# A change to a kernel

A Trainium2 kernel in Tile. Each change is traced through the code before it is run; then its result is given, and at the end why.

## The inputs

From the reference program:

~~~python
D_MODEL = 1024
BATCH = 1
SEQ = 256
DEPTH = 2
N_META = 16
BLOCK_Q = 128
HEAD_DIM = 128
FOX_HEADS = 4
SB_HEADS = 4
FOX_WIDTH = FOX_HEADS * HEAD_DIM
SB_WIDTH = SB_HEADS * HEAD_DIM
LRU_WIDTH = 512
LRU_BLOCKS = 8
LRU_BLOCK_DIM = LRU_WIDTH // LRU_BLOCKS
LRU_C = 8.0
CONV_WIDTH = 4
N_BRANCH = 3
D_FF = 2816
N_EXPERTS = 8
TOP_K = 2
D_FF_EXPERT = 3584
N_DENSE = (DEPTH + 1) // 2
N_MOE = DEPTH // 2
RMS_EPS = 1e-6
NEG = -1e30
SPLIT_SIZES = (3 * FOX_WIDTH, FOX_HEADS, 3 * SB_WIDTH, LRU_WIDTH, LRU_WIDTH, N_BRANCH * D_MODEL)
IN_COLS = 3 * FOX_WIDTH + FOX_HEADS + 3 * SB_WIDTH + 2 * LRU_WIDTH + N_BRANCH * D_MODEL
kernel_name = 'hybrid_fox_stickbreak_rglru_moe'
_drawn_inputs = setup_inputs
def setup_inputs(seed: int = 0) -> dict:
    key = jax.random.key(seed)
    ks = iter(jax.random.split(key, 40))
    f32 = jnp.float32
    def nrm(shape, scale):
        return jax.random.normal(next(ks), shape, f32) * scale
    u = jax.random.uniform(next(ks), (DEPTH, LRU_WIDTH), f32, 0.9, 0.999)
    a_base = u ** (1.0 / LRU_C)
    lru_lambda = jnp.log(a_base) - jnp.log1p(-a_base)
    return {
        'x': nrm((BATCH, SEQ, D_MODEL), 1.0),
        'meta_tokens': nrm((N_META, D_MODEL), 1.0),
        'g_mix': 1.0 + nrm((DEPTH, D_MODEL), 0.02),
        'w_in': nrm((DEPTH, D_MODEL, IN_COLS), D_MODEL ** -0.5),
        'b_forget': 3.0 + nrm((DEPTH, FOX_HEADS), 0.5),
        'b_gate': nrm((DEPTH, N_BRANCH * D_MODEL), 0.02),
        'conv_w': nrm((DEPTH, CONV_WIDTH, LRU_WIDTH), CONV_WIDTH ** -0.5),
        'conv_b': nrm((DEPTH, LRU_WIDTH), 0.02),
        'lru_wa': nrm((DEPTH, LRU_BLOCKS, LRU_BLOCK_DIM, LRU_BLOCK_DIM), LRU_BLOCK_DIM ** -0.5),
        'lru_ba': nrm((DEPTH, LRU_WIDTH), 0.02),
        'lru_wx': nrm((DEPTH, LRU_BLOCKS, LRU_BLOCK_DIM, LRU_BLOCK_DIM), LRU_BLOCK_DIM ** -0.5),
        'lru_bx': nrm((DEPTH, LRU_WIDTH), 0.02),
        'lru_lambda': lru_lambda,
        'w_fox_o': nrm((DEPTH, FOX_WIDTH, D_MODEL), FOX_WIDTH ** -0.5),
        'w_sb_o': nrm((DEPTH, SB_WIDTH, D_MODEL), SB_WIDTH ** -0.5),
        'w_lru_o': nrm((DEPTH, LRU_WIDTH, D_MODEL), LRU_WIDTH ** -0.5),
        'w_out': nrm((DEPTH, D_MODEL, D_MODEL), D_MODEL ** -0.5),
        'g_ffn': 1.0 + nrm((DEPTH, D_MODEL), 0.02),
        'ffn_w_gate': nrm((N_DENSE, D_MODEL, D_FF), D_MODEL ** -0.5),
        'ffn_w_up': nrm((N_DENSE, D_MODEL, D_FF), D_MODEL ** -0.5),
        'ffn_w_down': nrm((N_DENSE, D_FF, D_MODEL), D_FF ** -0.5),
        'router_w': nrm((N_MOE, D_MODEL, N_EXPERTS), D_MODEL ** -0.5),
        'moe_w_gate': nrm((N_MOE, N_EXPERTS, D_MODEL, D_FF_EXPERT), D_MODEL ** -0.5),
        'moe_w_up': nrm((N_MOE, N_EXPERTS, D_MODEL, D_FF_EXPERT), D_MODEL ** -0.5),
        'moe_w_down': nrm((N_MOE, N_EXPERTS, D_FF_EXPERT, D_MODEL), D_FF_EXPERT ** -0.5),
        'g_final': 1.0 + nrm((D_MODEL,), 0.02),
    }
def setup_inputs(seed=0):
    import zlib
    import numpy as np
    out = dict(_drawn_inputs(seed))
    spreads = {}
    factors = {'b_gate': 2.87, 'lru_ba': 12.923, 'lru_bx': 7.556, 'g_final': 7.935}
    for name, (base, spread) in spreads.items():
        noise = np.random.default_rng([zlib.crc32(name.encode()), seed]).standard_normal(out[name].shape)
        drawn = base * np.exp(spread * noise) if base else spread * noise
        out[name] = __import__('jax').numpy.asarray(drawn.astype(out[name].dtype))
    for name, factor in factors.items():
        out[name] = (out[name] * factor).astype(out[name].dtype)
    return out
~~~

## The kernel

This version passes the check below. Parts that the changes do not touch are left out, as marked.

~~~python
import math
from contextlib import ExitStack
import concourse.bass as bass
import concourse.tile as tile
from concourse import mybir
F32 = mybir.dt.float32
F32R = mybir.dt.float32r
BF16 = mybir.dt.bfloat16
I32 = mybir.dt.int32
AF = mybir.ActivationFunctionType
OP = mybir.AluOpType
AX = mybir.AxisListType
PSUM = bass.MemoryType.PSUM
P = 128
D = 1024
KD = D // P
N_META = 16
SEQ = 256
T = N_META + SEQ
DEPTH = 2
HEADS = 4
LT = 4
CONV = 4
FT = 22
NEXP = 8
FE = 3584
FJ = FE // 512
EPS = 1e-6
# ... lines 29 to 36 stand in the diff
ALLBIG = "B" * 8
PAIRS = ((0, 1), (2, 3), (4, 5), (6, 7))
UNIT = 2048
HALF = 1024
# ... lines 41 to 46 stand in the diff
        for j in range(FJ):
            seq.append(("gu", e, j))
            if j:
                seq.append(("d", e, j - 1))
        seq.append(("d", e, FJ - 1))
    return seq
_PCOLS = [
    ("g_mix", DEPTH * 8), ("g_ffn", DEPTH * 8), ("b_gate", DEPTH * 24), ("conv_w", DEPTH * 16),
# ... lines 55 to 63 left out
QT = ((0, 16, 416), (16, 128, 272), (144, 128, 0))
class Stream:
    def __init__(self, nc, w, raws, hl, nhl, first, last):
        self.nc, self.w = nc, w
        self.ring = list(raws)
        self.at = 0
        self.hl, self.nhl = hl, nhl
        self.next_dma, self.end = first, last
        self.next_hi = self.next_lo = 2 * first
# ... lines 73 to 79 stand in the diff
        self.ring = self.ring[self.at:] + self.ring[:self.at] + list(makers)
        self.at = len(self.ring) - n
        for _ in range(n):
            self.dma()
    def once(self, maker):
        self.apart.add(self.next_dma)
        self.dma(maker=maker)
# ... lines 87 to 101 left out
    def spare(self):
        self.ring = self.ring[self.at:] + self.ring[:self.at]
        self.at = 0
        return self.ring.pop(0)()
    def release(self, u):
        self.used.add(u)
        while self.oldest in self.used:
            self.used.remove(self.oldest)
            if self.oldest not in self.apart:
                self.dma()
            self.oldest += 1
    def high(self):
# ... lines 114 to 120 stand in the diff
        hi = self.hl.tile([P, HALF], F32R, name="whi", bufs=self.nhl + 1)
        self.nc.scalar.activation(hi, src, AF.Copy)
        self.halves[h] = [hi, src]
# ... lines 124 to 130 stand in the diff
            return
        hi, src = self.halves[h]
        lo = self.hl.tile([P, HALF], F32R, name="wlo", bufs=self.nhl)
        self.nc.vector.tensor_tensor(lo, src, hi.bitcast(F32), op=OP.subtract)
        self.halves[h] = (hi, lo)
        self.next_lo += 1
        if h % 2:
            del self.units[h // 2]
            self.release(h // 2)
    def ahead(self, n):
        while self.next_hi < min(self.cur + n + 1, 2 * self.end):
            self.high()
        while self.next_lo < min(self.cur + n, 2 * self.end):
            self.low()
# ... lines 145 to 151 stand in the diff
    def block(self, width):
        if self.pos % HALF == 0:
            self.advance()
        o = self.pos % HALF
        self.pos += width
        return tuple(x if x is None else x[:, o:o + width] for x in self.halves[self.cur])
def build(tc, nc, A, out, dbg=None):
    ctx = ExitStack()
    with ctx:
        ctx.enter_context(tc.manual_schedule())
        _build(ctx, tc, nc, A, out, dbg or {})
# ... lines 163 to 169 stand in the diff
    rawp = ctx.enter_context(tc.tile_pool(name="rawp", bufs=NRAW))
    hlp = ctx.enter_context(tc.tile_pool(name="hlp", bufs=NHL))
    psum = ctx.enter_context(tc.tile_pool(name="psum", bufs=1, space=PSUM))
    dense = ExitStack()
    late = ctx.enter_context(tc.tile_pool(name="late", bufs=1, side="right"))
    def late_tile(nm):
        return late.tile([P, KD, T], F32R, name=nm)
    def late_unit(nm):
        return lambda: late_tile(nm).rearrange("p c t -> p (c t)")[:, :UNIT].bitcast(F32)
    dn = dense.enter_context(tc.tile_pool(name="dn", bufs=1, side="right"))
    BANKS = {"acc": 3, "s": 2, "t": 2, "o": 1, "bt": 2}
    turn = [0, ("acc", "s", "t", "acc", "s", "t", "acc")]
    def wide():
        turn[0] += 1
        return bank(turn[1][turn[0] % len(turn[1])])
    def bank(tag):
        return psum.tile([P, 512], F32, name=tag, bufs=BANKS[tag])
# ... lines 187 to 192 left out
    st = Stream(nc, w, units_of(rawp, NRAW), hlp, NHL, 0, dbg.get("units", UNITS))
# ... lines 194 to 198 left out
    def pp(name, layer, n, j=0):
        o, c = POFF[name]
        per = c // DEPTH
        return par[:, o + layer * per + j:o + layer * per + j + n]
# ... lines 203 to 210 left out
    ident = const.tile([P, P], F32, name="ident")
    G.memset(ident, 0.0)
    G.affine_select(ident, ident, pattern=[[-1, P]], compare_op=OP.not_equal, fill=1.0, base=0,
                    channel_multiplier=1)
    identr = const.tile([HEADS, HEADS], F32R, name="identr")
    G.tensor_copy(identr, ident[:HEADS, :HEADS])
    def mm3(ps, wh, wl, xh, xl, start, stop):
        PE.matmul(ps, lhsT=wh, rhs=xh, start=start, stop=False)
        PE.matmul(ps, lhsT=wh, rhs=xl, start=False, stop=False)
        PE.matmul(ps, lhsT=wl, rhs=xh, start=False, stop=stop)
    def split_to(hi, lo, src):
        S.activation(hi, src, AF.Copy)
        V.tensor_tensor(lo, src, hi.bitcast(F32), op=OP.subtract)
    def log1p_a(x, a, b):
        V.tensor_scalar(a, x, 2.0, None, op0=OP.add)
        V.reciprocal(a, a)
        G.tensor_tensor(a, x, a, op=OP.mult)
        G.tensor_tensor(b, a, a, op=OP.mult)
# ... lines 229 to 253 left out
        S.activation(tm[0], tm[0], AF.Exp, scale=-1.0)
# ... lines 255 to 260 left out
        V.tensor_tensor(tm[0], tm[0], tm[3], op=OP.add)
        V.tensor_scalar(c8[:, 0], tm[0], -8.0, None, op0=OP.mult)
        V.tensor_scalar(c8[:, 1], tm[0], 8.0, None, op0=OP.mult)
    class Norm:
# ... lines 265 to 267 left out
            self.room = late_tile("lt").bitcast(F32)
            self.sq = self.room[:, 0, :]
            self.h, self.l = [], []
            self.xs = [late_tile("xh"), late_tile("xl")]
        def split(self, c, hi=S):
            g = pp(self.g, self.layer, 1, c)
            a, b = (x[:, c, :] for x in self.xs)
            if hi is S:
                S.activation(a, hT[c], AF.Copy, scale=g)
            else:
                hi.tensor_scalar(a, hT[c], g, None, op0=OP.mult)
            V.scalar_tensor_tensor(b, hT[c], g, a.bitcast(F32), op0=OP.mult, op1=OP.subtract)
            self.h.append(a)
            self.l.append(b)
        def square(self, c):
            sq = self.room[:, c, :]
# ... lines 284 to 293 left out
    def gemm(x, n, a, kn, t0=0):
        for k in range(kn):
            wh, wl = st.block(P)
# ... lines 297 to 301 left out
    def mixer(layer, nm, head_start, tile_done):
# ... lines 303 to 305 left out
        mxa, mx, at = ExitStack(), ExitStack(), ExitStack()
        with mxa:
            wa = mxa.enter_context(tc.tile_pool(name=f"mixa{layer}", bufs=2, side="right"))
            lk = mx.enter_context(tc.tile_pool(name=f"lru{layer}", bufs=1, side="right"))
            wk = at.enter_context(tc.tile_pool(name=f"att{layer}", bufs=2, side="right"))
# ... lines 311 to 318 left out
            for t0, nq, c0 in QT:
# ... lines 320 to 323 left out
                G.affine_select(m, m, pattern=[[1, nk]], compare_op=OP.is_gt, fill=NEG, base=1 - nq,
                                channel_multiplier=1)
# ... lines 326 to 346 left out
            count = {"heads": 2 * HEADS, "lru": LT}
# ... lines 348 to 360 left out
            def forget():
# ... lines 362 to 390 left out
                for n, (j, x) in enumerate(parts):
                    t0, nj, _ = QT[j]
# ... lines 393 to 403 left out
            def head(kind, h, q, k, v, aoh, aol):
# ... lines 405 to 485 left out
                for t0, nq, c0 in qts:
                    nk = t0 + nq
                    base = 0 if fox else T - nk
                    for i in range(3):
# ... lines 490 to 497 left out
                        else:
                            dst = p1[:n, 256:384]
# ... lines 500 to 515 left out
            def lru(xp, xg, dst):
                u = lk.tile([P, LT, T], F32, name="lu")
                for c in range(LT):
                    cw = [pp("conv_w", layer, 1, j * LT + c) for j in range(CONV)]
# ... lines 520 to 551 left out
                for c in range(LT):
                    cc = layer * LT + c
                    S.activation(sg[:, c, :], r[:, c, :], AF.Tanh, scale=c8[:, 1, cc:cc + 1])
                yield
                for c in range(LT):
                    cc = layer * LT + c
# ... lines 558 to 578 left out
            lt_ = late_tile("lt")
# ... lines 580 to 617 left out
            xg = lk.tile([P, LT, T], F32, name="lxg")
# ... lines 619 to 629 left out
            mg_ = late_tile("mg").bitcast(F32)
            mg = [mg_[:, c, :] for c in range(KD)]
            mp_ = Pair([], [])
            def merged(c, step):
                if step == 0:
                    b_, i_ = ("fox", "sb")[c // HEADS], c % HEADS
                    mp_.h.append(wa.tile([P, T], F32R, name=f"{b_}h{i_}", bufs=1))
                    mp_.l.append(wa.tile([P, T], F32R, name=f"{b_}l{i_}", bufs=1))
# ... lines 638 to 640 left out
            for bi, b in enumerate(("sb", "fox", "lru")):
# ... lines 642 to 653 left out
                src = Pair([x[0] for x in ao[b]], [x[1] for x in ao[b]])
                acc = wide if b == "lru" else spare
# ... lines 656 to 695 left out
    def ffn(nm, head_start, tile_done):
        fx = ExitStack()
        with fx:
            wk = fx.enter_context(tc.tile_pool(name="ffn", bufs=2, side="right"))
            hid = Pair([], [])
            rstd = None
            held = None
            def hidden(step):
# ... lines 704 to 706 left out
                if step == 0:
                    hid.h.append(wk.tile([P, T], F32R, name=f"hh{f}", bufs=1))
                    hid.l.append(wk.tile([P, T], F32R, name=f"hl{f}", bufs=1))
# ... lines 710 to 758 left out
    em = {}
    def after_heads():
        em["rawb"] = ctx.enter_context(tc.tile_pool(name="rawb", bufs=NRAWB))
        st.more(*units_of(em["rawb"], NRAWB))
    def before_last():
        me = em["pool"] = ctx.enter_context(tc.tile_pool(name="moe_early", bufs=1))
        for n_ in ("nh", "nl"):
            em[n_] = me.tile([P, 2, D], F32R, name=n_)
        em["sqs"] = me.tile([P, 256], F32, name="sqs")
        em["ssq8"] = me.tile([P, 2, 4], F32, name="ssq8")
        em["s3"] = me.tile([P, 2], F32, name="s3")
        tri = me.tile([P, P], BF16, name="tri")
# ... lines 771 to 777 stand in the diff
        G.tensor_copy(oneb, ones)
# ... lines 779 to 787 stand in the diff
        o, c = POFF["router"]
        V.tensor_tensor(rg, par[:, o:o + c].rearrange("p (k e) -> p k e", e=NEXP),
                        pp("g_ffn", 1, 8)[:, :, None].to_broadcast([P, KD, NEXP]), op=OP.mult)
        turn[1] = ("acc", "s")
    def by_tokens(c):
        if c == 0:
            em["lg"] = [bank("t") for _ in range(2)]
        if c % 2 == 0:
            em["tp"] = bank("o")
        p = em["tp"].rearrange("p (t c f) -> p t c f", t=2, c=2)
        tok = [hT[c][:, N_META + t * P:N_META + (t + 1) * P] for t in range(2)]
        for t in range(2):
            PE.matmul(em["lg"][t][:, :NEXP], lhsT=tok[t], rhs=em["rg"][:, c, :], start=c == 0, stop=c == KD - 1)
# ... lines 801 to 809 left out
        V.tensor_tensor(em["nl"][:, :, d], em["tp"].rearrange("p (t f) -> p t f", t=2),
                        em["nh"][:, :, d].bitcast(F32), op=OP.subtract)
# ... lines 812 to 820 left out
    h1, d1 = mk("g_ffn", 0)
# ... lines 822 to 824 left out
        ffn(h1["n"], h1["s"][1], d2)
    if not dbg.get("stop"):
        mixer(1, h2["n"], h2["s"][1], last_done)
    if dbg.get("dump"):
        for c in range(KD):
            nc.sync.dma_start(out[:, c * T:(c + 1) * T], hT[c])
        dense.close()
# ... lines 832 to 841 stand in the diff
            G.tensor_tensor(acc[t][d], em["nh"][:, t, cs].bitcast(F32), em["nl"][:, t, cs].bitcast(F32), op=OP.add)
    residual(0)
    more = units_of(ctx.enter_context(tc.tile_pool(name="rawc", bufs=NRAWC)), NRAWC)
    st.more(*more)
    XG = {}
    me = em["pool"]
    L = me.tile([P, 2, NEXP], F32, name="L")
# ... lines 849 to 855 stand in the diff
    V.tensor_tensor(gt, Lj, Le, op=OP.is_gt)
    V.tensor_tensor(eq, Lj, Le, op=OP.is_equal)
    V.tensor_tensor(eq, eq, lower[:, None].to_broadcast(big), op=OP.mult)
    V.tensor_tensor(gt, gt, eq, op=OP.add)
    sel = me.tile([P, 2, NEXP], F32, name="sel")
    selb = me.tile([P, 2, NEXP], BF16, name="selb")
    V.tensor_reduce(sel, gt, axis=AX.X, op=OP.add)
    V.tensor_scalar(selb, sel, 2.0, None, op0=OP.is_lt)
    V.tensor_scalar(sel, sel, 2.0, None, op0=OP.is_lt)
    keep_clock(8, em["nh"][:, 0, :512], 64)
    pp_ = bank("acc")
    PE.matmul(pp_[:, 0:8], lhsT=tri, rhs=selb[:, 0, :], start=True, stop=True)
    PE.matmul(pp_[:, 8:16], lhsT=oneb, rhs=selb[:, 0, :], start=True, stop=False)
    PE.matmul(pp_[:, 8:16], lhsT=tri, rhs=selb[:, 1, :], start=False, stop=True)
    PE.matmul(pp_[:, 16:24], lhsT=oneb, rhs=selb[:, 0, :], start=True, stop=False)
    PE.matmul(pp_[:, 16:24], lhsT=oneb, rhs=selb[:, 1, :], start=False, stop=True)
    keep_clock(8, em["nh"][:, 0, :512], 32)
    s3 = em["s3"]
    V.tensor_reduce(s3, em["ssq8"][:, :, :3], axis=AX.X, op=OP.add)
# ... lines 875 to 959 stand in the diff
    S.activation(mx_, eps.to_broadcast([P, 2]), AF.Exp)
    posr = me.tile([P, 2, NEXP], F32, name="posr")
    combr = me.tile([P, 2, NEXP], F32, name="combr")
    V.tensor_copy(posr[:, :, 0], pos[:, :, 0])
    fast = Run(KINDS, GROUPS, posr, combr)
    fast.onehot(0)
    low_part(KD - 1)
    residual(1)
    V.reciprocal(ssq, ssq)
    for t in range(2):
        V.tensor_scalar(L[:, t, :], L[:, t, :], ssq[:, t:t + 1], None, op0=OP.mult)
    V.tensor_reduce(mx_, L, axis=AX.X, op=OP.max)
    V.tensor_tensor(comb, L, mx_[:, :, None].to_broadcast([P, 2, NEXP]), op=OP.subtract)
    st.advance()
    S.activation(comb, comb, AF.Exp)
    for c2 in range(4):
# ... lines 976 to 982 stand in the diff
    V.tensor_tensor(comb, comb, mx_[:, :, None].to_broadcast([P, 2, NEXP]), op=OP.mult)
    ranks = em["ranks"]
    for q, r in enumerate(RANKS):
        G.memset(ranks[:, q:q + 1], float(r))
    pair_ = [em["sqs"][:, i * 64:(i + 1) * 64].rearrange("p (a b) -> p a b", a=NEXP) for i in range(2)]
    quad = em["sqs"][:, 128:].rearrange("p (t a b) -> p t a b", t=2, a=NEXP)
# ... lines 989 to 1001 stand in the diff
        yield
        V.tensor_tensor(a, a, b, op=OP.add)
        V.tensor_reduce(rank, a, axis=AX.X, op=OP.add)
        V.tensor_tensor(a, rank[:, None, :].to_broadcast(sq), ranks[:, :, None].to_broadcast(sq), op=OP.is_equal)
        yield
        V.tensor_tensor(b, a, em["index"][:, None, :].to_broadcast(sq), op=OP.mult)
        V.tensor_reduce(idx, b, axis=AX.X, op=OP.add)
        V.tensor_copy(idxi, idx)
        yield
        for src, dst in ((pos, posr), (comb, combr)):
            V.tensor_tensor(quad, src[:, :, None, :].to_broadcast([P, 2, NEXP, NEXP]),
# ... lines 1013 to 1058 stand in the diff
        o = POFF["g_final"][0] + 4 * d
        gfin[d] = bank(("s", "o")[d])
        for c in range(4):
            PE.matmul(gfin[d][:, c * P:(c + 1) * P], lhsT=par[:, o + c:o + c + 1].to_broadcast([P, P]),
                      rhs=ident, start=True, stop=True)
# ... lines 1064 to 1070 stand in the diff
            else:
                S.activation(rfin[:, t:t + 1], s4[:, t, 1:2], AF.Sqrt, bias=s4[:, t, 0:1], scale=1.0 / D)
        if d == 0:
            V.tensor_scalar(s4[:, :, 0], s4[:, :, 0], 1.0 / D, EPS, op0=OP.mult, op1=OP.add)
    rfin = one([P, 2], F32, "rfin")
    def result():
        fin = XG["fin"]
        for t in range(2):
            r = rfin[:, t:t + 1]
            V.reciprocal(r, r)
            S.activation(fin[:, t, 0], fin[:, t, 0], AF.Copy, scale=r)
            V.scalar_tensor_tensor(fin[:, t, 1], acc[t][1], r, gfin[1], op0=OP.mult, op1=OP.mult)
# ... lines 1083 to 1101 stand in the diff
                    if k in (3, 6) and pending:
# ... lines 1103 to 1168 stand in the diff
                if turnover and j == FJ - 2:
                    run.onehot(i + 1)
                if j == 0:
# ... lines 1172 to 1179 stand in the diff
                    if j == FJ - 1 and d == 0:
                        hidden(q, j)
# ... lines 1182 to 1191 stand in the diff
            for d in range(2):
                for k in range(4):
                    if final and d and k > 1:
                        for _ in range(-(-len(pending) // (4 - k))):
# ... lines 1196 to 1221 stand in the diff
        if q < 1:
# ... lines 1223 to 1261 stand in the diff
    f32 = np.float32
    h = np.concatenate([x["meta_tokens"], x["x"][0]], axis=0)
    hT = np.ascontiguousarray(h.T.reshape(KD, P, T).transpose(1, 0, 2)).reshape(P, KD * T)
    par = np.zeros((P, PCOLS), f32)
    def put(name, a):
        o, c = POFF[name]
        par[:a.shape[0], o:o + c] = a
# ... lines 1269 to 1272 left out
    put("g_ffn", feat(x["g_ffn"]))
# ... lines 1274 to 1291 left out
    pos = [0, 0]
# ... lines 1293 to 1301 left out
    def cols(m, c0, width=P):
        for k in range(m.shape[0] // P):
            emit(m[k * P:(k + 1) * P, c0:c0 + width])
    base = {"fox": 0, "sb": 1540}
# ... lines 1306 to 1350 left out
~~~

## The check

Each version is built for the chip and then run in the instruction-level simulator with its race detector on. The run must end, and the outputs must be finite and agree with the reference within bounds. A version can fail by a data race, a semaphore race, a deadlock, NaN or inf, wrong values, a read of memory that it has not written, or a refusal by the build. The simulator fills memory that was never written with NaN and refuses most reads of bytes that still belong to an earlier tile. Tile gives a tile its slot at its first write; tiles of one tag take their slots in the order in which the code first writes them, while other ready work may be reordered; a deadlock over slots is found when the kernel is built. The race detector takes semaphore waits and drains, with what follows from them, as order. Queue order serves between TensorE's matmuls and transposes, except in the row-tile case below; on another engine it does not order a compute instruction's write after an earlier compute instruction's read, whatever the distance. It also counts as data races, when nothing orders them, two engines on one PSUM bank and 32-partition quadrant, reads included; two matmuls from different row tiles of one tiling mode into one bank and quadrant; and two Pool instructions in which different Q7 cores both read or both write the same 16 partitions, the cores being counted from each operand's start partition. A wait on an engine's compute instruction covers its earlier compute instructions. Most reads of SBUF or PSUM bytes last written under another tensor's name are refused, padding included.

## Change 1, to the kernel above

~~~diff
--- before.py
+++ after.py
@@ -29,8 +29,9 @@
 NEG = -1e30
 QSCALE = 128 ** -0.5
 CAP = 96
-PASSES = -(-SEQ // CAP)
 SMALL = 64
+MORE = CAP - SMALL
+PASSES = -(-(SEQ - SMALL) // CAP)
 RANKS = (0, 5, 1, 6, 2, 3, 4, 7)
 KINDS = "BSBSBBBS"
 GROUPS = ((0,), (1, 2), (3, 4), (5, 6, 7))
@@ -41,6 +42,7 @@
 DENSE_UNITS = 109
 EXP_UNITS = 42
 UNITS = DENSE_UNITS + NEXP * EXP_UNITS
+WHOLE = set(range(DENSE_UNITS, UNITS))
 def expert_order():
     seq = []
     for e in range(NEXP):
@@ -73,7 +75,7 @@
         self.cur = 2 * first - 1
         self.units, self.halves = {}, {}
         self.pos, self.first = 0, 2 * first
-        self.whole, self.src = set(), lambda u: w[u]
+        self.src = lambda u: w[u]
         self.used, self.oldest, self.apart = set(), first, set()
     def more(self, *makers):
         n = len(makers)
@@ -114,7 +116,7 @@
         h = self.next_hi
         u, s = divmod(h, 2)
         src = self.units[u][:, s * HALF:(s + 1) * HALF]
-        if u in self.whole:
+        if u in WHOLE:
             self.halves[h] = (src, None)
             self.next_hi += 1
             return
@@ -124,7 +126,7 @@
         self.next_hi += 1
     def low(self):
         h = self.next_lo
-        if h // 2 in self.whole:
+        if h // 2 in WHOLE:
             self.next_lo += 1
             if h % 2:
                 del self.units[h // 2]
@@ -145,7 +147,7 @@
     def advance(self):
         if self.cur < self.pos // HALF + self.first:
             self.halves.pop(self.cur, None)
-            if self.cur % 2 and self.cur // 2 in self.whole:
+            if self.cur % 2 and self.cur // 2 in WHOLE:
                 self.release(self.cur // 2)
             self.cur += 1
             self.ahead(self.nhl)
@@ -163,7 +165,7 @@
 def _build(ctx, tc, nc, A, out, dbg):
     V, S, G, PE = nc.vector, nc.scalar, nc.gpsimd, nc.tensor
     w = A["w"]
-    NRAW, NHL, NRAWB, NRAWC = 6, 3, 4, 1
+    NRAW, NHL, NRAWB, NRAWC = 6, 3, 4, 2
     def units_of(pool, n):
         return [lambda: pool.tile([P, UNIT], F32, name="raw")] * n
     const = ctx.enter_context(tc.tile_pool(name="const", bufs=1))
@@ -771,7 +773,7 @@
         oneb = me.tile([P, P], BF16, name="oneb")
         lower = me.tile([P, NEXP, NEXP], F32, name="lower")
         slots = me.tile([P, CAP], F32, name="slots")
-        slots2 = me.tile([P, 2 * SMALL], F32, name="slots2")
+        wide = me.tile([P, 2 * P], F32, name="wide")
         ranks = me.tile([P, NEXP], F32, name="ranks")
         index = me.tile([P, NEXP], F32, name="index")
         G.affine_select(tri, ones, pattern=[[1, P]], compare_op=OP.is_gt, fill=0.0, base=0, channel_multiplier=-1)
@@ -779,9 +781,11 @@
         G.affine_select(lower, ones[:, :64].rearrange("p (a b) -> p a b", a=NEXP), pattern=[[1, NEXP], [-1, NEXP]],
                         compare_op=OP.is_gt, fill=0.0, base=0, channel_multiplier=0)
         G.iota(slots, pattern=[[1, CAP]], base=1, channel_multiplier=0, allow_small_or_imprecise_dtypes=True)
-        G.iota(slots2, pattern=[[0, 2], [1, SMALL]], base=1, channel_multiplier=0, allow_small_or_imprecise_dtypes=True)
+        G.iota(wide[:, :P], pattern=[[0, 2], [1, SMALL]], base=1, channel_multiplier=0, allow_small_or_imprecise_dtypes=True)
+        G.iota(wide[:, P:], pattern=[[0, 4], [1, MORE]], base=1 + SMALL, channel_multiplier=0,
+               allow_small_or_imprecise_dtypes=True)
         G.iota(index, pattern=[[1, NEXP]], base=0, channel_multiplier=0, allow_small_or_imprecise_dtypes=True)
-        for k_, v_ in (("tri", tri), ("oneb", oneb), ("lower", lower), ("slots", slots), ("slots2", slots2),
+        for k_, v_ in (("tri", tri), ("oneb", oneb), ("lower", lower), ("slots", slots), ("wide", wide),
                        ("ranks", ranks), ("index", index)):
             em[k_] = v_
         rg = em["rg"] = dn.tile([P, KD, NEXP], F32, name="rg")
@@ -832,10 +836,11 @@
         return
     dense.close()
     mo = ctx.enter_context(tc.tile_pool(name="moe", bufs=1))
-    tri, oneb, lower, slots, slots2 = em["tri"], em["oneb"], em["lower"], em["slots"], em["slots2"]
+    tri, oneb, lower, slots, wide_ = em["tri"], em["oneb"], em["lower"], em["slots"], em["wide"]
     def one(shape, dt, nm):
         return mo.tile(shape, dt, name=nm, bufs=1)
-    acc = [[one([P, 512], F32, f"hacc{t}{d}") for d in range(2)] for t in range(2)]
+    accs = [one([P, D], F32, f"hacc{t}") for t in range(2)]
+    acc = [[accs[t][:, d * 512:(d + 1) * 512] for d in range(2)] for t in range(2)]
     def residual(d):
         cs = slice(d * 512, (d + 1) * 512)
         for t in range(2):
@@ -849,7 +854,7 @@
     for t in range(2):
         V.tensor_copy(L[:, t, :], em["lg"][t][:, :NEXP])
     big = [P, 2, NEXP, NEXP]
-    es = me.tile([P, 512], F32, name="es")
+    es = me.tile([P, 384], F32, name="es")
     gt, eq = (es[:, i * P:(i + 1) * P].rearrange("p (t a b) -> p t a b", t=2, a=NEXP) for i in range(2))
     Lj = L[:, :, None, :].to_broadcast(big)
     Le = L[:, :, :, None].to_broadcast(big)
@@ -875,85 +880,83 @@
     V.tensor_scalar(s3, s3, 1.0 / D, EPS, op0=OP.mult, op1=OP.add)
     pos = me.tile([P, 2, NEXP], F32, name="pos")
     V.scalar_tensor_tensor(pos, pp_[:, :16].rearrange("p (t e) -> p t e", t=2), 1.0, sel, op0=OP.add, op1=OP.mult)
-    tiles = {}
-    def kept(pool, shape, dt, nm):
-        if nm not in tiles:
-            tiles[nm] = pool.tile(shape, dt, name=nm)
-        return tiles[nm]
+    def spare_half(name):
+        return hlp.tile([P, HALF], F32R, name=name, bufs=NHL + (name == "whi"))
     class Run:
         def __init__(self, kinds, groups, pos, comb):
             self.kinds, self.groups, self.pos, self.comb = kinds, groups, pos, comb
-            self.x, self.oh, self.at, self.turn = {}, {}, {}, 0
+            self.x = {}
             self.group = {q: i for i, g in enumerate(groups) for q in g}
         def small(self, q):
             return self.kinds[q] == "S"
-        def first(self, i):
-            return SMALL if any(self.small(q) for q in self.groups[i]) else 0
+        def slots(self, q):
+            return SMALL if self.small(q) else CAP
+        def width(self, q):
+            return 256 if self.small(q) else 384
         def onehot(self, i):
-            oh = [kept(me, [P, 2 * SMALL + 2 * CAP], F32R, f"oh{t}") for t in range(2)]
+            self.n = sum(self.slots(q) for q in self.groups[i])
+            self.oh = [me.tile([P, 256], F32R, name=f"oh{t}")[:, :self.n] for t in range(2)]
             o = 0
-            for q in sorted(self.groups[i], key=lambda q: not self.small(q)):
-                n = 2 * SMALL if self.small(q) else CAP
-                self.at[q] = o
+            for q in self.groups[i]:
+                n = self.slots(q)
                 for t in range(2):
-                    V.tensor_scalar(oh[t][:, o:o + n], slots2 if self.small(q) else slots, self.pos[:, t, q:q + 1], None,
-                                    op0=OP.is_equal)
-                self.oh[q] = [oh[t][:, o:o + n] for t in range(2)]
+                    V.tensor_scalar(self.oh[t][:, o:o + n], slots[:, :n], self.pos[:, t, q:q + 1], None, op0=OP.is_equal)
                 o += n
-            self.all = [oh[t][:, self.first(i):o] for t in range(2)]
         def gather(self, i, c2, tag):
             if c2 == 0:
+                self.xg = mo.tile([P, KD, 256 if i % 2 else 192], F32, name=f"xg{i % 2}")
+                o = 0
                 for q in self.groups[i]:
-                    if self.small(q):
-                        self.x[q] = kept(mo, [P, KD, SMALL], F32, "xn")
-                    else:
-                        self.turn = 1 - self.turn
-                        self.x[q] = [kept(mo, [P, KD, CAP], F32R, f"{n}{self.turn}") for n in ("xgh", "xgl")]
+                    self.x[q] = self.xg[:, :, o:o + self.slots(q)]
+                    o += self.slots(q)
             p = bank(tag)
-            n = self.all[0].shape[1]
+            n = self.n
             for c in range(2):
                 cc = 2 * c2 + c
                 for k, src in enumerate((em["nh"], em["nl"])):
                     for t in range(2):
-                        PE.matmul(p[:, c * n:(c + 1) * n], lhsT=src[:, t, cc * P:(cc + 1) * P], rhs=self.all[t],
+                        PE.matmul(p[:, c * n:(c + 1) * n], lhsT=src[:, t, cc * P:(cc + 1) * P], rhs=self.oh[t],
                                   start=k + t == 0, stop=k + t == 2)
-            def part(q, c):
-                o = c * n + (0 if self.small(q) else self.at[q] - self.first(i))
-                return p[:, o:o + (SMALL if self.small(q) else CAP)], pp("g_ffn", 1, 1, 2 * c2 + c)
-            for q in self.groups[i]:
-                for c in range(2):
-                    src, g = part(q, c)
-                    if self.small(q):
-                        V.tensor_scalar(self.x[q][:, 2 * c2 + c, :], src, g, None, op0=OP.mult)
-                    else:
-                        S.activation(self.x[q][0][:, 2 * c2 + c, :], src, AF.Copy, scale=g)
-            for q in self.groups[i]:
-                if not self.small(q):
-                    for c in range(2):
-                        src, g = part(q, c)
-                        h, l = (x[:, 2 * c2 + c, :] for x in self.x[q])
-                        V.scalar_tensor_tensor(l, src, g, h.bitcast(F32), op0=OP.mult, op1=OP.subtract)
-        def slot_rms(self, i):
+            for c in range(2):
+                cc = 2 * c2 + c
+                g, src = pp("g_ffn", 1, 1, cc), p[:, c * n:(c + 1) * n]
+                if c:
+                    V.tensor_scalar(self.xg[:, cc, :n], src, g, None, op0=OP.mult)
+                else:
+                    S.activation(self.xg[:, cc, :n], src, AF.Copy, scale=g)
+        def by_slot(self, q, oht, scales=False):
+            w = P if self.small(q) else 2 * P
+            ohd = spare_half("whi")[:, :512].bitcast(F32)
+            ohd = [ohd[:, t * 256:(t + 1) * 256] for t in range(2)]
+            for t in range(2):
+                V.tensor_scalar(ohd[t][:, :w], wide_[:, :w], self.pos[:, t, q:q + 1], None, op0=OP.is_equal)
             p = bank("o")
-            for q in self.groups[i]:
-                n = self.oh[q][0].shape[1]
+            for i in range(w // P):
                 for t in range(2):
-                    PE.matmul(p[:n, q:q + 1], lhsT=self.oh[q][t].bitcast(F32), rhs=ssq[:, t:t + 1], start=t == 0, stop=t == 1)
-                V.tensor_copy(rs[:n, q:q + 1], p[:n, q:q + 1])
+                    PE.transpose(p[:, (2 * i + t) * P:(2 * i + t + 1) * P], ohd[t][:, i * P:(i + 1) * P], ident)
+            S.activation(oht[:, :2 * w], p[:, :2 * w], AF.Copy)
+            if scales:
+                p = bank("o")
+                for i in range(2):
+                    for t in range(2):
+                        PE.matmul(p[:, i:i + 1], lhsT=ohd[t][:, i * P:(i + 1) * P], rhs=ssq[:, t:t + 1], start=t == 0,
+                                  stop=t == 1)
+                V.tensor_copy(rs, p[:, :2])
     def again_by_tokens(t, d):
         if t == d == 0:
             for n in ("nh", "nl"):
                 em[n] = me.tile([P, 2, D], F32R, name=n)
         cs = slice(d * 512, (d + 1) * 512)
-        split_to(em["nh"][:, t, cs], em["nl"][:, t, cs], acc[t][d])
+        h, r = em["nh"][:, t, cs], ssq[:, t:t + 1]
+        S.activation(h, acc[t][d], AF.Copy, scale=r)
+        V.scalar_tensor_tensor(em["nl"][:, t, cs], acc[t][d], r, h.bitcast(F32), op0=OP.mult, op1=OP.subtract)
     ssq = me.tile([P, 2], F32, name="ssq")
     comb = one([P, 2, NEXP], F32, "comb")
     mx_ = one([P, 2], F32, "mx")
-    rs = one([P, NEXP], F32, "rs")
+    rs = one([P, 2], F32, "rs")
     cnt = me.tile([P, 1], F32, name="cnt")
     cnti = one([P, 1], I32, "cnti")
     cn = me.tile([P, NEXP], F32, name="cn")
-    V.tensor_reduce(cnt, pp_[:, 16:24], axis=AX.X, op=OP.max)
     V.tensor_copy(cn, pp_[:, 16:24])
     for t in range(2):
         S.activation(ssq[:, t:t + 1], em["ssq8"][:, t, 3:4], AF.Sqrt, bias=em["s3"][:, t:t + 1], scale=1.0 / D)
@@ -976,7 +979,7 @@
         fast.gather(0, c2, ("acc", "s")[c2 % 2])
     for n in ("nh", "nl"):
         st.once(lambda: me.tile([P, 2, D], F32R, name=n).rearrange("p t f -> p (t f)").bitcast(F32))
-    S.activation(rs[:, :2], ssq, AF.Silu)
+    S.activation(rs, ssq, AF.Silu)
     V.tensor_tensor(comb, comb, sel, op=OP.mult)
     V.tensor_reduce(mx_, comb, axis=AX.X, op=OP.add)
     V.reciprocal(mx_, mx_)
@@ -989,13 +992,14 @@
     rank = one([P, NEXP], F32, "rank")
     idx = one([P, NEXP], F32, "idx")
     idxi = one([P, NEXP], I32, "idxi")
-    flag = one([P, 1], F32, "flag")
-    flagi = one([P, 1], I32, "flagi")
+    caps = one([P, NEXP], F32, "caps")
+    cnr = one([P, NEXP], F32, "cnr")
     sq = [P, NEXP, NEXP]
     def rank_steps():
         a, b = pair_
-        V.tensor_scalar(cn[:, 0:1], cn[:, 0:1], 2.0 * SEQ, None, op0=OP.add)
-        cj, ce = cn[:, None, :].to_broadcast(sq), cn[:, :, None].to_broadcast(sq)
+        V.tensor_copy(cnr, cn)
+        V.tensor_scalar(cnr[:, 0:1], cn[:, 0:1], 2.0 * SEQ, None, op0=OP.add)
+        cj, ce = cnr[:, None, :].to_broadcast(sq), cnr[:, :, None].to_broadcast(sq)
         V.tensor_tensor(a, cj, ce, op=OP.is_gt)
         V.tensor_tensor(b, cj, ce, op=OP.is_equal)
         V.tensor_tensor(b, b, lower, op=OP.mult)
@@ -1013,46 +1017,41 @@
                             a[:, None].to_broadcast([P, 2, NEXP, NEXP]), op=OP.mult)
             V.tensor_reduce(dst, quad, axis=AX.X, op=OP.add)
             yield
-        V.tensor_tensor(b[:, 0], a[:, 1], cn, op=OP.mult)
-        V.tensor_reduce(flag, b[:, 0], axis=AX.X, op=OP.add)
-        V.scalar_tensor_tensor(flag, flag, float(CAP - SMALL), cnt, op0=OP.add, op1=OP.max)
-        V.tensor_copy(flagi, flag)
+        V.tensor_scalar(caps, rank, float(NEXP - 1 - KINDS.count("S")), float(-MORE), op0=OP.is_gt, op1=OP.mult)
+        V.tensor_scalar(caps, caps, float(CAP), None, op0=OP.add)
+        V.tensor_tensor(cnr, cn, caps, op=OP.subtract)
+        V.tensor_reduce(cnt, cnr, axis=AX.X, op=OP.max)
+        V.tensor_scalar(cnt, cnt, 0.0, None, op0=OP.max)
         V.tensor_copy(cnti, cnt)
         yield
-    def room(name):
-        return mo.tile([P, 512], F32R, name=name, bufs=2)
-    def transpose_h(h, dst):
-        p = bank("acc")
-        for b in range(4):
-            PE.transpose(p[:, b * CAP:(b + 1) * CAP], h[:CAP, b * P:(b + 1) * P], ident[:CAP, :CAP])
-        split_to(*dst, p[:, :4 * CAP])
-    def transpose_small(h, dst):
-        p = bank("acc")
-        for b in range(2):
-            PE.transpose(p[:, b * P:(b + 1) * P], h[:, b * P:(b + 1) * P], ident)
-        V.tensor_copy(dst, p[:, :256])
-    def slots_by_token(run, q, oht):
-        p = bank("o")
-        n = run.oh[q][0].shape[1]
-        for t in range(2):
-            PE.transpose(p[:n, t * P:(t + 1) * P], run.oh[q][t].bitcast(F32), ident)
-        S.activation(oht[:n], p[:n, :256], AF.Copy)
-    def split_y(ys, y):
-        ys += [room(n) for n in ("eh", "el")]
-        split_to(*(x[:CAP] for x in ys), y[:CAP])
-    def scatter(run, q, oht, ys, t, d, tag):
+    def products(a, x, y, w, start, stop):
+        for g in range(2):
+            PE.matmul(a[g * SMALL:(g + 1) * SMALL, :256], lhsT=x, rhs=w[:, g * 256:(g + 1) * 256], start=start,
+                      stop=stop and y is None)
+        if y is not None:
+            for r in range(4):
+                PE.matmul(a[r * MORE:(r + 1) * MORE, 256:384], lhsT=y, rhs=w[:, r * P:(r + 1) * P], start=False, stop=stop,
+                          tile_position=(0, r * MORE))
+    def scatter(run, q, oht, ys, t, g, tag):
+        p = bank(tag).rearrange("p (d c) -> p d c", d=2)
+        r = slice(g * SMALL, (g + 1) * SMALL)
+        for i, y in enumerate(ys):
+            PE.matmul(p, lhsT=oht[r, t * P:(t + 1) * P], rhs=y[r, :, :256], start=i == 0, stop=run.small(q) and i == 1)
+        if not run.small(q):
+            for b in range(2):
+                r = slice((2 * g + b) * MORE, (2 * g + b + 1) * MORE)
+                for i, y in enumerate(ys):
+                    PE.matmul(p[:, :, b * P:(b + 1) * P], lhsT=oht[r, (2 + t) * P:(3 + t) * P], rhs=y[r, :, 256:], start=False,
+                              stop=b == i == 1, tile_position=(r.start, 0))
+        o = accs[t].rearrange("p (d c) -> p d c", d=2)[:, :, g * 256:(g + 1) * 256]
+        V.scalar_tensor_tensor(o, p, run.comb[:, t, q:q + 1], o, op0=OP.mult, op1=OP.add)
+    def scatter_half(run, q, oht, ys, t, d, tag):
         p = bank(tag)
-        for i in range(2):
-            PE.matmul(p, lhsT=oht[:CAP, t * P:(t + 1) * P], rhs=ys[i][:CAP], start=i == 0, stop=i == 1)
+        for g in range(2):
+            r = slice(g * SMALL, (g + 1) * SMALL)
+            for i, y in enumerate(ys):
+                PE.matmul(p[:, g * 256:(g + 1) * 256], lhsT=oht[r, t * P:(t + 1) * P], rhs=y[r, d, :256], start=i == 0, stop=i == 1)
         V.scalar_tensor_tensor(acc[t][d], p, run.comb[:, t, q:q + 1], acc[t][d], op0=OP.mult, op1=OP.add)
-    def scatter_small(run, q, oht, y, t, g, ds, tag):
-        p = bank(tag)
-        r = slice(g * SMALL, (g + 1) * SMALL)
-        PE.matmul(p[:, :256 * len(ds)], lhsT=oht[r, t * P:(t + 1) * P].bitcast(F32),
-                  rhs=y[r, ds[0] * 256:(ds[-1] + 1) * 256], start=True, stop=True)
-        for i, d in enumerate(ds):
-            o = acc[t][d][:, g * 256:(g + 1) * 256]
-            V.scalar_tensor_tensor(o, p[:, i * 256:(i + 1) * 256], run.comb[:, t, q:q + 1], o, op0=OP.mult, op1=OP.add)
     gfin = [None, None]
     s4 = one([P, 2, 2], F32, "s4")
     def g_final(d):
@@ -1064,7 +1063,7 @@
     def square_sums(d):
         fin = XG["fin"]
         for t in range(2):
-            scratch = me.tile([P, 512], F32, name="es")
+            scratch = spare_half("whi")[:, :512].bitcast(F32)
             S.activation(scratch, acc[t][d], AF.Square, accum_out=s4[:, t, d:d + 1])
             if d == 0:
                 V.tensor_tensor(fin[:, t, d], acc[t][d], gfin[d], op=OP.mult)
@@ -1083,19 +1082,20 @@
             for d in (1, 0):
                 nc.sync.dma_start(out[t * P:(t + 1) * P, d * 512:(d + 1) * 512], fin[:, t, d])
     pending = []
-    def experts(st, run, qs):
+    def experts(st, run, first):
         hid, dn_, oht = {}, {}, {}
         def hidden(q, j):
             h = hid.get((q, j), ())
             if len(h) == 1:
-                if run.small(q):
-                    h.append(room("eh")[:, :256].bitcast(F32))
-                    transpose_small(h[0], h[1])
-                else:
-                    h += [room(n)[:, :4 * CAP] for n in ("eh", "el")]
-                    transpose_h(h[0], h[1:])
+                w = run.width(q)
+                h.append(spare_half("whi")[:, :384].bitcast(F32))
+                p = bank("acc")
+                for b in range(w // P):
+                    PE.transpose(p[:, b * P:(b + 1) * P], h[0][:, b * P:(b + 1) * P], ident)
+                V.tensor_copy(h[1][:, :w], p[:, :w])
         def gate_up(q, j, last):
             gu = []
+            n, w = run.slots(q), run.width(q)
             for m in range(2):
                 a = bank(("acc", "s")[m])
                 for k in range(KD):
@@ -1103,66 +1103,56 @@
                         pending.pop(0)()
                     if k == 0 and m == 1 and last:
                         hidden(*last)
-                    wh, wl = st.block(512)
-                    if run.small(q):
-                        for g in range(2):
-                            PE.matmul(a[g * SMALL:(g + 1) * SMALL, :256], lhsT=run.x[q][:, k, :],
-                                      rhs=wh[:, g * 256:(g + 1) * 256], start=k == 0, stop=k == KD - 1)
-                    else:
-                        mm3(a[:CAP], *(x[:, k, :] for x in run.x[q]), wh, wl, k == 0, k == KD - 1)
+                    x = run.x[q][:, k, :]
+                    products(a, x[:, :SMALL], x[:, SMALL:] if n > SMALL else None, st.block(512)[0], k == 0, k == KD - 1)
                 gu.append(a)
-            s = me.tile([P, 512], F32, name="es")
-            n, c = (P, 256) if run.small(q) else (CAP, 512)
-            r = rs[:n, q:q + 1]
-            S.activation(s[:n, :c], gu[0][:n, :c], AF.Silu, scale=r)
-            V.scalar_tensor_tensor(s[:n, :c], gu[1][:n, :c], r, s[:n, :c], op0=OP.mult, op1=OP.mult)
+            s = me.tile([P, 384], F32, name="es")
+            if first and q == 0:
+                for i, c in enumerate((slice(0, 256), slice(256, 384))):
+                    r = rs[:, i:i + 1]
+                    S.activation(s[:, c], gu[0][:, c], AF.Silu, scale=r)
+                    V.scalar_tensor_tensor(s[:, c], gu[1][:, c], r, s[:, c], op0=OP.mult, op1=OP.mult)
+            else:
+                S.activation(s[:, :w], gu[0][:, :w], AF.Silu)
+                V.tensor_tensor(s[:, :w], gu[1][:, :w], s[:, :w], op=OP.mult)
             hid[q, j] = [s]
         def down(q, j, d, k):
-            a = dn_[q][d]
-            h = hid[q, j][1:]
-            wh, wl = st.block(512)
-            start, stop = j == k == 0, j == FJ - 1 and k == 3
-            if run.small(q):
-                for g in range(2):
-                    PE.matmul(a[g * SMALL:(g + 1) * SMALL, :256],
-                              lhsT=h[0][:, k % 2 * P + k // 2 * SMALL:k % 2 * P + (k // 2 + 1) * SMALL],
-                              rhs=wh[:, g * 256:(g + 1) * 256], start=start, stop=stop)
+            h = hid[q, j][1]
+            o = k % 2 * P + k // 2 * SMALL
+            products(dn_[q][d], h[:, o:o + SMALL], None if run.small(q) else h[:, 256 + k * MORE:256 + (k + 1) * MORE],
+                     st.block(512)[0], j == k == 0, j == FJ - 1 and k == 3)
+        def results(q, d, ys, final):
+            a, w = dn_[q][d], run.width(q)
+            if d == 0:
+                ys += [spare_half("wlo")[:, :768].rearrange("p (d c) -> p d c", d=2) for _ in range(2)]
+            split = lambda: split_to(*(y[:, d, :w] for y in ys), a[:, :w])
+            if d == 0 or final:
+                split()
             else:
-                mm3(a[:CAP], *(x[:, k * CAP:(k + 1) * CAP] for x in h), wh, wl, start, stop)
-        def results(q, d, ys, final):
-            a = dn_[q][d]
-            tag = "acc" if final else "o"
-            if run.small(q):
-                if d == 0:
-                    ys.append(room("eh").bitcast(F32))
-                copy = lambda: S.activation(ys[0][:, d * 256:(d + 1) * 256], a[:, :256], AF.Copy)
-                ds = (d,) if final else (0, 1)
-                work = [lambda t=t, g=g: scatter_small(run, q, oht[q], ys[0], t, g, ds, tag)
-                        for t in range(2) for g in range(2)]
-                if not final and d == 0:
-                    work = []
-            else:
-                ys = []
-                copy = lambda: split_y(ys, a)
-                work = [lambda t=t: scatter(run, q, oht[q], ys, t, d, tag) for t in range(2)]
-            if d == 0 or final:
-                copy()
-            else:
-                pending.append(copy)
-            pending.extend(work)
-            if final:
-                pending.append(lambda: square_sums(d))
-        for q in qs:
-            alone = len(qs) == 1
+                pending.append(split)
+            if final and run.small(q):
+                pending.extend([lambda t=t: scatter_half(run, q, oht[q], ys, t, d, "acc") for t in range(2)])
+            elif d:
+                pending.extend([lambda t=t, g=g: scatter(run, q, oht[q], ys, t, g, "acc" if final else "o")
+                                for t in range(2) for g in range(2)])
+            if final and (d or run.small(q)):
+                pending.extend([lambda i=i: square_sums(i) for i in ((d,) if run.small(q) else (0, 1))])
+        for q in range(NEXP):
             final = q == NEXP - 1
             i = run.group[q]
             turnover = q == run.groups[i][-1] and not final
             ys = []
             last = None
+            oht[q] = mo.tile([P, 4 * P], F32R, name="oht")
+            if q == 0:
+                pending.append(lambda: run.by_slot(0, oht[0], first))
+                if first:
+                    ranking = rank_steps()
+                    pending.extend([lambda: next(ranking)] * 6)
             for j in range(FJ):
                 gate_up(q, j, last)
                 last = (q, j)
-                if alone and j == FJ - 4:
+                if first and q == 0 and j == FJ - 4:
                     load_order()
                     for n in range(4):
                         pending.append(lambda n=n: again_by_tokens(n // 2, n % 2))
@@ -1172,8 +1162,8 @@
                     continue
                 if j == 1:
                     dn_[q] = [bank("t"), bank("t")]
-                    oht[q] = mo.tile([P, 2 * P], F32R, name="oht", bufs=1)
-                    pending.append(lambda q=q: slots_by_token(run, q, oht[q]))
+                    if q:
+                        pending.append(lambda q=q: run.by_slot(q, oht[q]))
                 for d in range(2):
                     for k in range(4):
                         down(q, j - 1, d, k)
@@ -1182,10 +1172,8 @@
                     if final and j == FJ - 2:
                         pending.append(lambda d=d: g_final(d))
             if turnover:
-                for c2 in range(2 if alone else 4):
+                for c2 in range(4):
                     run.gather(i + 1, c2, ("s", "acc")[c2 % 2])
-                if not alone:
-                    run.slot_rms(i + 1)
             if final:
                 S.activation(mx_, ssq, AF.Sqrt)
                 XG["fin"] = st.spare().rearrange("p (t d f) -> p t d f", t=2, d=2)
@@ -1196,26 +1184,16 @@
                             pending.pop(0)()
                     down(q, FJ - 1, d, k)
                 results(q, d, ys, final)
-            if alone:
-                for c2 in range(2, 4):
-                    run.gather(i + 1, c2, ("s", "acc")[c2 % 2])
-                run.slot_rms(i + 1)
-                while pending:
-                    pending.pop(0)()
-        if NEXP - 1 in qs:
-            while pending:
-                pending.pop(0)()
-            result()
+        while pending:
+            pending.pop(0)()
+        result()
     SP = mybir.EngineType.SP
+    pending = []
     order = {}
     def load_order():
         for q in range(1, NEXP):
             order[q] = nc.values_load(idxi[0:1, q:q + 1], engines=[SP], min_val=1, max_val=NEXP - 1,
                                       skip_runtime_bounds_check_because="the index of an expert")
-    ring = st.ring[st.at:] + st.ring[:st.at]
-    def stays(i):
-        return lambda: tiles.setdefault(("unit", i), None) or tiles.__setitem__(("unit", i), ring[i]()) or tiles["unit", i]
-    st.ring, st.at = [stays(i) for i in range(len(ring))], 0
     by_unit = w[DENSE_UNITS:UNITS].rearrange("(e u) p f -> u e p f", e=NEXP)
     def unit(v):
         q, u = divmod(v - DENSE_UNITS, EXP_UNITS)
@@ -1223,39 +1201,24 @@
             return w[v]
         return by_unit[u][bass.ds(order[q], 1)].rearrange("e p f -> (e p) f")
     st.src = unit
-    st.whole = {DENSE_UNITS + q * EXP_UNITS + u for q in range(NEXP) if KINDS[q] == "S" for u in range(EXP_UNITS)}
-    pending += [lambda: None, lambda: fast.slot_rms(0)]
-    ranking = rank_steps()
-    pending += [lambda: next(ranking)] * 6
-    experts(st, fast, (0,))
-    def load(x):
-        return nc.values_load(x[0:1, 0:1], min_val=0, max_val=2 * SEQ,
-                              skip_runtime_bounds_check_because="a number of tokens")
-    full = load(flagi)
-    with tc.If(full <= CAP):
-        experts(st, fast, range(1, NEXP))
-    with tc.If(full > CAP):
-        most = load(cnti)
-        posg = me.tile([P, 2, NEXP], F32, name="posr")
-        def one_pass(r):
+    experts(st, fast, True)
+    left = nc.values_load(cnti[0:1, 0:1], min_val=0, max_val=SEQ,
+                          skip_runtime_bounds_check_because="a number of tokens")
+    for r in range(PASSES):
+        with tc.If(left > CAP * r):
+            posg = me.tile([P, 2, NEXP], F32, name="posr")
+            V.tensor_tensor(posg, pos, caps[:, None, :].to_broadcast([P, 2, NEXP]), op=OP.subtract)
             if r:
-                V.tensor_scalar(posg, pos, -float(CAP * r), None, op0=OP.add)
-            else:
-                V.tensor_copy(posg, pos)
-                G.memset(posg[:, :, 0], 0.0)
-            general = Run(ALLBIG, PAIRS, posg, comb)
-            again = Stream(nc, w, [stays(i) for i in range(len(ring))], hlp, NHL, DENSE_UNITS, UNITS)
+                V.tensor_scalar(posg, posg, -float(CAP * r), None, op0=OP.add)
+            ring = units_of(rawp, NRAW) + units_of(em["rawb"], NRAWB) + [late_unit(n) for n in ("xh", "xl", "lt", "mg")] + more
+            again = Stream(nc, w, ring, hlp, NHL, DENSE_UNITS, UNITS)
             for _ in ring:
                 again.dma()
+            general = Run(ALLBIG, PAIRS, posg, comb)
             general.onehot(0)
             for c2 in range(4):
                 general.gather(0, c2, ("acc", "s")[c2 % 2])
-            general.slot_rms(0)
-            experts(again, general, range(NEXP))
-        one_pass(0)
-        for r in range(1, PASSES):
-            with tc.If(most > CAP * r):
-                one_pass(r)
+            experts(again, general, False)
 def lay_out(inp, units=UNITS):
     import numpy as np
     x = {k: np.asarray(v) for k, v in inp.items()}
~~~

### Trace

1. The hunks, in order.
- Constants: `MORE = 32`; `PASSES = ceil(192/96) = 2`; `WHOLE` covers every expert unit.
- `Stream`: `self.whole` becomes `WHOLE`, so expert weights skip the hi/lo split and stay F32.
- `NRAWC` 1 to 2: one more 8 KiB raw slot.
- `slots2` becomes `wide` [P,256], filled by two iotas.
- `accs` two [P,1024] tiles, `acc` as slices; `es` 512 to 384 columns.
- `Run`: new `oh{t}` [P,256], `xg0`/`xg1`, `gather` evacuated by S and V, new `by_slot` (tag `whi`, bank `o`), `rs` [P,2].
- `again_by_tokens` scales by `ssq`.
- `rank_steps`: `caps`, `cnr`, `cnt`.
- `products`, `scatter`, `scatter_half`: tiled matmuls into banks `acc`, `s`, `t`, `o`.
- `square_sums` scratch from `whi`.
- `experts`: one loop over all q; `oht` [P,512] made per q; `ys` from `wlo`.
- Tail: `pending = []` again, the `If` on `flagi` replaced by a loop of `If(left > CAP*r)`.

2. Slots and `gather`. Group widths: (0,) 96; (1,2) 64+96 = 160; (3,4) 160; (5,6,7) 96+96+64 = 256; pairs 192. Odd groups get `xg1` with 256 columns (160, 192, 256), even groups `xg0` with 192 (96, 160, 192). All fit, and 2×256 = 512 fills one bank. `start=k + t == 0` for c = 1 clears the bank's bits after group c = 0 has finished, so only bits go, not data. S reads `p[:, :n]` and V reads `p[:, n:2n]` of one tile; Tile serialises two engines on one bank within a tensor, which closes that pair.

3. `products` in `gate_up`, big expert, k = 0. `a[0:64,:256]` and `a[64:128,:256]` are written with start, clearing the bits in all four quadrants. Then `a[r*32:(r+1)*32, 256:384]` with `start=False`, r = 0..3, finds clear bits and overwrites; k = 1..7 accumulate. The Trainium skill, "PSUM — Partial Sum Buffer", states this idiom: one first matmul per bank and quadrant, later groups on disjoint columns overwrite. All operands start at partition 0 with K = 128, so these are column tiles of one row tile. Column positions 0, 32, 64, 96 match the output partitions. Both operands are F32.

4. Layout through `hidden` and `down`. `s[g*64+slot, c]` holds feature 256g+c. Transposing block b gives `h1[f, b*128+g*64+slot]` for feature 256g+128b+f. Feature chunk k needs g = k//2, b = k%2, so `o = k % 2 * P + k // 2 * SMALL` gives 0, 128, 64, 192, which is right. Block 2 gives `h1[f, 256+32r+s]` for feature 128r+f, read at `256 + k * MORE`. For a small expert w = 256 and columns 256 onward are neither written nor read.

5. `by_slot`. `wide[:, :128]` is 1..64 twice, `wide[:,128:]` is 65..96 four times. Transposes land at columns (2i+t)·128, so `oht` columns t·128 hold the small part and (2+t)·128 the extra part, as `scatter` reads them. With `scales`, `rs[:,0]` serves columns 0:256 and `rs[:,1]` columns 256:384. It is popped at k = 3 of the first `gate_up`, before `rs` is read at its end. Does `oht` with one slot deadlock? `oht[q]` is first written by an entry queued at j = 1, behind the scatters of q−1 in the same first-in first-out list, so the old tile's readers come first.

6. Tags `whi` (4 slots) and `wlo` (3 slots). Per j one `h[1]` is taken and is finished after the next `down`; `ohd` lives only inside `by_slot`. `ys` takes 2 of 3 `wlo` slots, and its scatters pop during the next expert's first `gate_up` calls (four pops each), long before the next `results`. No cycle appears. The second `pending = []` rebinds the enclosing name before `experts` runs, so it is harmless.

7. `scatter` for q = 0 (big), first call t = 0, g = 0. It is queued at d = 1 and popped in q = 1's `gate_up`. `p = bank("o")`, one bank viewed as [128, 2, 256], all four quadrants written.
- First two matmuls: `r = slice(0, 64)`, K = 64, M = 128, rows 0–63.
- b = 0: `r = slice(0, 32)`, `tile_position=(0, 0)`, K = 32, M = 128, output `p[:, :, 0:128]`, two matmuls.
- b = 1: `r = slice(32, 64)`, `tile_position=(32, 0)`, K = 32, M = 128, output `p[:, :, 128:256]`, two matmuls.

The values would be right: row group 2g+b holds output column d·512 + 256g + 128b + c, matching `o`. But b = 0 and b = 1 are two different row tiles of one 32×128 tiling mode, and both write partitions 0–127 of the same bank. Disjoint columns do not help. The PSUM page cited in step 3 quotes that different row tiles cannot access one bank at the same time and that software must synchronise them. Tile gives two TensorE instructions queue order only, which does not serve across row tiles. The loop `for b in range(2)` issues the last b = 0 matmul and the first b = 1 matmul back to back, with the same `oht` and `ys` inputs already waited for, and no line puts a wait or another engine's access between them. This is a data race by the check's definition. For g = 1 the rows are 64 and 96, with the same result.

8. `scatter_half`, final expert q = 7 (small). g = 0 reads rows 0–63 and writes `p[:, 0:256]`; g = 1 reads rows 64–127 and writes `p[:, 256:512]` of the same `acc` bank, all quadrants. These are two row tiles of the 64×128 mode, a second race of the same kind. The removed `scatter_small` took a fresh `bank(tag)` for each g, and `scatter` for a small expert still does, so only these new forms write two row tiles of one mode into one PSUM tile.

9. Remaining places. `caps` is 64 for rank > 4, that is ranks 5, 6, 7, which `RANKS` places at q = 1, 3, 7, the "S" entries. `cnt` is the largest overflow, at most 192, covered by two passes. In an extra pass `posg = pos − caps` is negative for unselected tokens and matches no slot. `nh`/`nl` are rewritten by `again_by_tokens` from j = 3 of q = 0, before the gather at turnover. SBUF grows by 8 KiB for `rawc` while `room` and four `xgh`/`xgl` tiles go; the total cannot be formed from the printed lines. The matmul operand checks of the builder for `tile_position` and the strided output are not printed.

10. Weighing. No printed line shows a build refusal or a slot cycle. The first fault met in the run is the pair of row tiles in `scatter` for q = 0, present on every schedule since `experts(st, fast, True)` is unconditional; `scatter_half` repeats it later. The forecast is a data race on PSUM bank `o`.

Verdict before the run: it fails with a data race (chance of passing: 10 in 100).

### Result

The version failed with a data race.

~~~text
PsumBankConflict: PSUM bank conflict (core 0): PE WRITE(o_10252) and the earlier PE WRITE(o_10252) both use PSUM bank 2, partitions 0-31, and nothing orders them: the earlier instruction is PE instruction #6755 and engine PE is only synchronized with PE instructions through #6739. PSUM collision: two Tensor Engine matmuls from different row tiles (stationary operands at SBUF partitions 0 and 32, tiling mode 32x128) write the same PSUM bank quadrant (partitions 0-127 and 0-127) without ordering. The PE array runs different row tiles of one tiling mode concurrently; on trn2 this is NRT error 1004 (PSUM_COLLISION) at 4 or more fp32 columns per matmul and silently wrong sums at 1-2 columns.
Prior Instruction I-10256 :  PE Matmult out=[dt.float32@o_10252_set:[[512, 128], [256, 2], [1, 128]]] in=[dt.float32r@wlo_10203_set+256:[[1024, 32], [384, 2], [1, 128]], dt.float32r@oht_8930_set+256:[[512, 32], [1, 128]]] start_tensor_calc=False stop_tensor_calc=False tile_size=(32, 128) tile_position=(0, 0) 
Current Instruction I-10257 :  PE Matmult out=[dt.float32@o_10252_set+128:[[512, 128], [256, 2], [1, 128]]] in=[dt.float32r@wlo_10202_set+33024:[[1024, 32], [384, 2], [1, 128]], dt.float32r@oht_8930_set+16640:[[512, 32], [1, 128]]] start_tensor_calc=False stop_tensor_calc=False tile_size=(32, 128) tile_position=(32, 0) 
~~~

## Trying a fix

Step 7 found it: I-10256 is the last `b = 0` matmul and I-10257 the first `b = 1` one, row tiles 0 and 32 of mode 32x128 in `o_10252`, bank 2. Each row tile needs its own PSUM tile; step 8's `scatter_half` needs the same.

~~~diff
--- before.py
+++ after.py
@@ -1038,19 +1038,23 @@
         for i, y in enumerate(ys):
             PE.matmul(p, lhsT=oht[r, t * P:(t + 1) * P], rhs=y[r, :, :256], start=i == 0, stop=run.small(q) and i == 1)
-        if not run.small(q):
-            for b in range(2):
+        o = accs[t].rearrange("p (d c) -> p d c", d=2)[:, :, g * 256:(g + 1) * 256]
+        for b in range(1 if run.small(q) else 2):
+            if b:
+                p = bank(tag).rearrange("p (d c) -> p d c", d=2)
+            if not run.small(q):
                 r = slice((2 * g + b) * MORE, (2 * g + b + 1) * MORE)
                 for i, y in enumerate(ys):
-                    PE.matmul(p[:, :, b * P:(b + 1) * P], lhsT=oht[r, (2 + t) * P:(3 + t) * P], rhs=y[r, :, 256:], start=False,
-                              stop=b == i == 1, tile_position=(r.start, 0))
-        o = accs[t].rearrange("p (d c) -> p d c", d=2)[:, :, g * 256:(g + 1) * 256]
-        V.scalar_tensor_tensor(o, p, run.comb[:, t, q:q + 1], o, op0=OP.mult, op1=OP.add)
+                    PE.matmul(p[:, :, b * P:(b + 1) * P], lhsT=oht[r, (2 + t) * P:(3 + t) * P], rhs=y[r, :, 256:], start=i < b,
+                              stop=i == 1, tile_position=(r.start, 0))
+            c = slice(b * P, 256)
+            V.scalar_tensor_tensor(o[:, :, c], p[:, :, c], run.comb[:, t, q:q + 1], o[:, :, c], op0=OP.mult, op1=OP.add)
     def scatter_half(run, q, oht, ys, t, d, tag):
-        p = bank(tag)
         for g in range(2):
+            p = bank(tag)
             r = slice(g * SMALL, (g + 1) * SMALL)
             for i, y in enumerate(ys):
-                PE.matmul(p[:, g * 256:(g + 1) * 256], lhsT=oht[r, t * P:(t + 1) * P], rhs=y[r, d, :256], start=i == 0, stop=i == 1)
-        V.scalar_tensor_tensor(acc[t][d], p, run.comb[:, t, q:q + 1], acc[t][d], op0=OP.mult, op1=OP.add)
+                PE.matmul(p[:, :256], lhsT=oht[r, t * P:(t + 1) * P], rhs=y[r, d, :256], start=i == 0, stop=i == 1)
+            o = acc[t][d][:, g * 256:(g + 1) * 256]
+            V.scalar_tensor_tensor(o, p[:, :256], run.comb[:, t, q:q + 1], o, op0=OP.mult, op1=OP.add)
     gfin = [None, None]
     s4 = one([P, 2, 2], F32, "s4")
~~~

With tag `o`, which has one slot, the second tile waits for VectorE's read of the first, so both row tiles are ordered; with `acc` they take other banks or wait for release. `start=i < b` opens the second group, and VectorE adds only its written columns. No SBUF or PSUM slot is added. Later experts, the final phase and the extra passes have not been run yet, so a hidden second fault is the main risk. Chance of passing: 77 in 100.

The patched version passed the check.

The run passed, so nothing hidden behind the race failed this check; the patched version was not run on a chip. The patch cures the fault: with tag `o` the second row tile's matmuls use the same bank again, but follow VectorE's read of the first. It gives up accumulating both extra row groups of a `scatter` call for a big expert in one PSUM tile, and adds a VectorE add to each `scatter` call for a big expert and to each `scatter_half` call. `scatter_half`'s hunk was not tested alone. Nothing printed shows whether the extra passes ran.

## Why change 1 failed

The rule comes from the Trainium skill, "PSUM — Partial Sum Buffer": different row tiles cannot use one bank at once, and software must order them. Before the change, the big expert's `scatter` contracted `oht[:CAP, ...]` with `ys[i][:CAP]`, one row tile per bank.

On a chip. The page measured error 1004 from 4 fp32 columns per matmul. These matmuls write 2 × 128 columns, so a chip would be harmed too (not run).

The trace in hindsight. Step 7 decided it, and it holds, with the right pair of matmuls.

The run began, which settles the doubts of step 9 about SBUF space and the builder's checks on `tile_position` and the strided output; these rested on left-out lines. Step 9 dates the rewrite of `nh` and `nl` one `j` early: the entries are queued at j = 3, after that `gate_up`, and popped in `gate_up` for j = 4, still before the gather at turnover. It also confirms that the slot checks of steps 5 and 6 hide no build-time deadlock. The `scatter_half` race of step 8 was not reached in the failing run, and the patched version gives each of its row tiles a PSUM tile of its own. That q = 0 is the expert, as step 10 says, is likely; the message names no expert.

To carry over. When a change splits a matmul's contraction into partition slices of `lhsT` and `rhs`, list each matmul's start row, tile size and output bank and quadrant. Two different start rows of one tile size writing one bank and quadrant race under queue order alone, even on disjoint columns.
